# A change to a kernel

A Trainium2 kernel in Tile. Each change is traced through the code before it is run; then its result is given, and at the end why.

## The inputs

From the reference program:

~~~python
D_MODEL = 1024
BATCH = 1
SEQ = 1024
DEPTH = 1
GRID_W = 64
CTX_LEN = 256
RET_HEADS = 8
RET_DK = 64
RET_DV = 64
RET_W = RET_HEADS * RET_DK
RET_VW = RET_HEADS * RET_DV
RET_CHUNK = 128
NA_HEADS = 8
NA_DH = 64
NA_W = NA_HEADS * NA_DH
NA_WIN_H = 8
NA_WIN_W = 16
D_FF = 4 * D_MODEL
ROPE_BASE = 10000.0
EPS = 1e-6
NEG_INF = -1e30
IN_COLS = 2 * RET_W + 2 * RET_VW + 3 * NA_W + 2 * D_MODEL
SPLIT_AT = (RET_W, 2 * RET_W, 2 * RET_W + RET_VW, 2 * RET_W + 2 * RET_VW,
            2 * RET_W + 2 * RET_VW + NA_W, 2 * RET_W + 2 * RET_VW + 2 * NA_W,
            2 * RET_W + 2 * RET_VW + 3 * NA_W)
kernel_name = 'hybrid_retention_natten_dit_block'
_drawn_inputs = setup_inputs
def setup_inputs(seed: int = 0) -> dict:
    key = jax.random.key(seed)
    ks = jax.random.split(key, 18)
    def nrm(k, shape, s):
        return jax.random.normal(k, shape, jnp.float32) * s
    base_logit = jnp.asarray(np.log(2.0 ** (5 + np.arange(RET_HEADS)) - 1.0), jnp.float32)
    return {
        'x': nrm(ks[0], (BATCH, SEQ, D_MODEL), 1.0),
        'c': nrm(ks[1], (BATCH, D_MODEL), 1.0),
        'ctx': nrm(ks[2], (BATCH, CTX_LEN, D_MODEL), 1.0),
        'c_ctx': nrm(ks[3], (D_MODEL,), 1.0),
        'w_ada': nrm(ks[4], (DEPTH, D_MODEL, 6 * D_MODEL), 0.5 * D_MODEL ** -0.5),
        'b_ada': nrm(ks[5], (DEPTH, 6 * D_MODEL), 0.02),
        'norm_pre_mix': 1.0 + nrm(ks[6], (DEPTH, D_MODEL), 0.02),
        'norm_post_mix': 1.0 + nrm(ks[7], (DEPTH, D_MODEL), 0.02),
        'norm_pre_ffn': 1.0 + nrm(ks[8], (DEPTH, D_MODEL), 0.02),
        'norm_post_ffn': 1.0 + nrm(ks[9], (DEPTH, D_MODEL), 0.02),
        'w_in': nrm(ks[10], (DEPTH, D_MODEL, IN_COLS), D_MODEL ** -0.5),
        'ret_decay_logit': base_logit[None, None, :] + nrm(ks[11], (DEPTH, 2, RET_HEADS), 0.05),
        'w_ret_out': nrm(ks[12], (DEPTH, RET_VW, D_MODEL), RET_VW ** -0.5),
        'na_rpb': nrm(ks[13], (DEPTH, NA_HEADS, 2 * NA_WIN_H - 1, 2 * NA_WIN_W - 1), 0.02),
        'w_na_out': nrm(ks[14], (DEPTH, NA_W, D_MODEL), NA_W ** -0.5),
        'w_o': nrm(ks[15], (DEPTH, D_MODEL, D_MODEL), D_MODEL ** -0.5),
        'w_ff1': nrm(ks[16], (DEPTH, D_MODEL, D_FF), D_MODEL ** -0.5),
        'w_ff2': nrm(ks[17], (DEPTH, D_FF, D_MODEL), D_FF ** -0.5),
    }
def setup_inputs(seed=0):
    import zlib
    import numpy as np
    out = dict(_drawn_inputs(seed))
    spreads = {}
    factors = {'norm_pre_mix': 4.958,
     'norm_post_mix': 22.74,
     'norm_pre_ffn': 30.889,
     'norm_post_ffn': 32.518,
     'na_rpb': 30.199}
    for name, (base, spread) in spreads.items():
        noise = np.random.default_rng([zlib.crc32(name.encode()), seed]).standard_normal(out[name].shape)
        drawn = base * np.exp(spread * noise) if base else spread * noise
        out[name] = __import__('jax').numpy.asarray(drawn.astype(out[name].dtype))
    for name, factor in factors.items():
        out[name] = (out[name] * factor).astype(out[name].dtype)
    return out
~~~

## The kernel

This version passes the check below. Parts that the changes do not touch are left out, as marked.

~~~python
import itertools
from contextlib import ExitStack, nullcontext
import numpy as np
import concourse.bass as bass
import concourse.tile as tile
from concourse import mybir
from concourse.masks import make_identity
from concourse._compat import with_exitstack
F32 = mybir.dt.float32
F32R = mybir.dt.float32r
AF = mybir.ActivationFunctionType
ALU = mybir.AluOpType
I32 = mybir.dt.int32
PSUM = bass.MemoryType.PSUM
DRAM = bass.MemoryType.DRAM
D = 1024
N = 1024
NCTX = 256
H = 8
DH = 64
EPS = 1e-6
CH = 256
NC = N // CH
NEG = -1e30
NGB = 12
WO_AT = [7, 9, 11, 12]
GATE_AT = [-1 if i < 7 else round((i - 7) * 31 / (31 - 7)) for i in range(32)]
NA_AT = [-1, -1, 1, 2, 4, 5, 6, 7, 8, 10, 12, 14, 15, 15, 15, 15]
C_PD = 0
C_ND = 512
C_WI = 1024
C_WJ = 1280
C_SEL = 1284
C_BLK = 1286
C_MASK = 1288
C_COS = 2184
C_SIN = 3208
C_END = 4232
def shape_constants():
# ... lines 40 to 75 left out
    t[:, C_COS:C_COS + N] = np.tile(np.cos(ang).T, (4, 1))
    t[:, C_SIN:C_SIN + N] = np.tile(np.sin(ang).T, (4, 1))
    return t
@with_exitstack
def block_kernel(ctx: ExitStack, tc: tile.TileContext, x, c, ctx_in, c_ctx, w_ada, b_ada, n_pre_mix, n_post_mix,
# ... lines 81 to 83 left out
    class Pools:
        def __init__(self, stack, name, tags=(), side="left"):
            self.stack, self.name, self.side, self.pools = stack, name, side, {}
            for tag in tags:
                self.of(tag)
        def of(self, tag):
            if tag not in self.pools:
                self.pools[tag] = self.stack.enter_context(
                    tc.tile_pool(name=f"{self.name}_{tag}", bufs=1, side=self.side, reuse_waits="tile"))
            return self.pools[tag]
        def tile(self, shape, dt, name, tag=None, bufs=1):
            return self.of(tag or name).tile(shape, dt, name=name, tag=tag or name, bufs=bufs)
    def pool(stack, name, _, side="left", tags=()):
        return Pools(stack, name, tags, side)
    def behind(ins):
        return nullcontext() if ins is None else tc.issue_after(ins.ins)
    def bcast_rows(ap, n):
        return bass.AP(tensor=ap.tensor, offset=ap.offset, ap=[[0, 128], [1, n]])
    const = ctx.enter_context(tc.tile_pool(name="const", bufs=1))
    sbig, spre = ExitStack(), ExitStack()
    pre = pool(spre, "pre", 1, side="right", tags=("row",))
    def row():
        return pre.tile([128, N], F32, name="row", tag="row", bufs=3)
    big = pool(sbig, "big", 2, side="right", tags=("big0", "big1"))
    dram = ctx.enter_context(tc.tile_pool(name="dram", bufs=1, space=DRAM))
    ps = ctx.enter_context(tc.tile_pool(name="ps", bufs=1, space=PSUM))
    banks = {"mm": 2, "sloc": 2, "sctx": 1, "pt": 2, "po": 1}
    turn = itertools.cycle(("mm", "sloc", "mm", "sloc", "sctx"))
    def psum(tag):
        return ps.tile([128, 512], F32, name=tag, tag=tag, bufs=banks[tag])
    def acc():
        return psum(next(turn))
    ident = const.tile([128, 128], F32, name="ident")
    make_identity(nc, ident)
    small = const.tile([128, C_MASK - C_WI], F32, name="small")
# ... lines 119 to 122 left out
    def scratch(name, n, shape):
        return [dram.tile(shape, F32, name=f"{name}{k}") for k in range(n)]
# ... lines 125 to 130 left out
    ck_na = dram.tile([512, NCTX], F32, name="ck_na")
    toep = dram.tile([16 * 8, 8, 16, 24], F32, name="toep")
    toep1 = dram.tile([8, H, 31, 24], F32, name="toep1")
    grow = scratch("grow", 2, [1, D])
    arow = dram.tile([1, 4 * D], F32, name="arow")
    def split(hi_out, lo_out, src, hi_eng=None, lo_eng=None):
        first = (hi_eng or a.copy)(hi_out, src)
        (lo_eng or v).tensor_tensor(lo_out, src, hi_out.bitcast(F32), op=ALU.subtract)
        return first
    class Weights:
        def __init__(self, stack, name, raw, hi, lo, raw_pool=None, side="left"):
            self.pools = itertools.cycle([pool(stack, name, 1, side=side, tags=("raw", "hi", "lo"))] if isinstance(stack, ExitStack) else stack)
            self.bufs, self.name = (raw, hi, lo), name
            self.raw_pool = raw_pool or next(self.pools)
        def raw(self, k, n):
            return self.raw_pool.tile([128, k, n], F32, name=f"{self.name}raw", tag="raw", bufs=self.bufs[0])
        def load(self, src, k, n, lo_eng=None, halves=False, parts=1):
# ... lines 148 to 150 left out
            hi = p_.tile([128, k, n], F32R, name=f"{self.name}hi", tag="hi", bufs=self.bufs[1])
            lo = p_.tile([128, k, n], F32R, name=f"{self.name}lo", tag="lo", bufs=self.bufs[2])
            if halves:
                rv_ = raw[:].rearrange("p k (h two d) -> p two k h d", two=2, d=32)
                for s in range(2):
                    hv, lv = (t[:, :, s * 128:(s + 1) * 128].rearrange("p k (h d) -> p k h d", d=32) for t in (hi, lo))
                    split(hv, lv, rv_[:, s], lo_eng=lo_eng)
            else:
                for s in range(parts):
                    ks = slice(s * k // parts, (s + 1) * k // parts)
                    split(hi[:, ks], lo[:, ks], raw[:, ks], lo_eng=lo_eng)
            return hi, lo
    def mm3(ps, ks, l, r):
        for k in range(ks):
            lh, ll = l(0, k), l(1, k)
            rh, rl = r(0, k), r(1, k)
            pe.matmul(ps, lh, rh, start=(k == 0), stop=False)
            pe.matmul(ps, lh, rl, start=False, stop=False)
            pe.matmul(ps, ll, rh, start=False, stop=(k == ks - 1))
    chain = []
    def rsqrt(p, va, n, tag):
        it = p.tile([128, n], I32, name="it", tag=tag + "_i", bufs=2)
        v.tensor_scalar(it[:], va.bitcast(I32), 1, None, ALU.logical_shift_right)
        v.tensor_scalar(it[:], it[:], -1.0, 1597463007.0, ALU.mult, ALU.add)
        r = p.tile([128, n], F32, name="r", tag=tag + "_r", bufs=2)
        t = p.tile([128, n], F32, name="t", tag=tag + "_t", bufs=1)
        src = it[:].bitcast(F32)
        for _ in range(3):
# ... lines 179 to 184 left out
    def rstd_of(p, ss, n, tag):
        va = p.tile([128, n], F32, name="va", tag=tag + "_va", bufs=2)
        v.tensor_scalar(va[:], ss, 1.0 / D, EPS, ALU.mult, ALU.add)
        return rsqrt(p, va[:], n, tag)
    one = const.tile([128, 1], F32, name="one")
    v.memset(one[:], 1.0)
    oner = const.tile([128, 1], F32R, name="oner")
    v.tensor_copy(oner[:], one[:])
    vt = const.tile([128, 96], F32, name="vt")
    cs = const.tile([128, 8, 32], F32, name="cs")
    s1 = const.tile([128, 8, 2], F32, name="s1")
    b1 = const.tile([128, 8, 2], F32, name="b1")
    s2 = const.tile([128, 8], F32, name="s2")
    b2 = const.tile([128, 8], F32, name="b2")
    smid = ExitStack()
    mid = pool(smid, "mid", 1)
    lg = mid.tile([128, 2, H], F32, name="lg")
    lgs = mid.tile([128, H], F32, name="lgs")
    gch = mid.tile([128, H], F32, name="gch")
    kwt = mid.tile([128, H, 2, 2], F32, name="kwt")
    s0 = mid.tile([128, H, DH], F32, name="s0")
# ... lines 206 to 208 left out
    ctk = midc.tile([128, H, NCTX], F32R, name="ctk")
    ctv = midc.tile([128, 2, 512], F32, name="ctv")
    with ExitStack() as st:
        hT = [big.tile([128, 2, 8, 512], F32R, name="hT", tag=f"big{k}") for k in range(2)]
        hcp = pool(st, "hcp", 1)
        hc = hcp.tile([128, 2, 8, NCTX], F32R, name="hc")
        wp = Weights(st, "win", 3, 2, 2, side="right")
        def load_in(c0, **kw):
            return wp.load(w_in[0, :, c0:c0 + 256], 8, 256, **kw)
        sa = st.enter_context(ExitStack())
        pa = pool(sa, "pa", 1)
        def columns(pa, srcs, out):
            n = sum(src.shape[0] for src in srcs) // 128
            rows = pa.tile([n, 128], F32, name="rows", tag=f"rows{n}", bufs=1)
            r0 = 0
            for src in srcs:
                r1 = r0 + src.shape[0] // 128
                sy.dma_start(rows[r0:r1, :], src.rearrange("(k p) -> k p", p=128))
                r0 = r1
            pt0 = psum("pt")
            pe.transpose(pt0[:, :n], rows[:, :], ident[:n, :n])
            v.tensor_copy(out, pt0[:, :n])
        def loaded(src, t0, t1, tiles, after=None):
            for t in range(t0, t1):
                xt = row() if len(tiles) < 3 and src is x else pa.tile([128, D], F32, name="xt", tag="xt", bufs=7)
                with behind(after):
                    sy.dma_start(xt[:], src[0, t * 128:(t + 1) * 128, :])
                tiles.append(xt)
        def normed(tiles):
            n = len(tiles)
            ss = pa.tile([128, n], F32, name="ss", tag=f"ss{n}", bufs=2)
            for t, xt in enumerate(tiles):
                a.activation(hc[:, 1, 4:8, :].rearrange("p k n -> p (k n)"), xt[:], AF.Square, accum_out=ss[:, t:t + 1])
            r = rstd_of(pa, ss[:], n, f"x{n}")
            for t, xt in enumerate(tiles):
                v.tensor_scalar(xt[:], xt[:], r[:, t:t + 1], None, ALU.mult)
        xs, cxs, loads = [], [], []
        loaded(x, 0, 1, xs)
        columns(pa, (c[0], c_ctx, b_ada[0], n_pre_mix[0]), vt[:, 0:72])
        sy.dma_start(small[:], tab[:, C_WI:C_MASK])
        sg = pa.tile([128, 16], F32, name="sg")
# ... lines 250 to 253 left out
        def modulated(xs, f, hi, lo, m, lo_eng):
            w = len(xs) * 128
            pt = psum("pt")
            for t, xt in enumerate(xs):
                pe.transpose(pt[:, t * 128:(t + 1) * 128], xt[:, f * 128:(f + 1) * 128], ident[:])
            a.activation(hi, pt[:, :w], AF.Identity, bias=b1[:, f, m:m + 1], scale=s1[:, f, m:m + 1])
            hh = pa.tile([128, 512], F32, name="hh", tag="hh", bufs=2)
            v.tensor_scalar(hh[:, :w], pt[:, :w], s1[:, f, m:m + 1], b1[:, f, m:m + 1], ALU.mult, ALU.add)
            lo_eng.tensor_tensor(lo, hh[:, :w], hi.bitcast(F32), op=ALU.subtract)
        pcol = psum("po")[:, 0:32].rearrange("p (b m) -> p b m", m=2)
        def ada_first(p):
            ap_ = acc()
            k0, k1 = 2 * p, 2 * p + 2
            for j in range(2):
# ... lines 268 to 272 left out
                ev = prb.tile([128, 256], F32, name="ev", tag="kw", bufs=2)
# ... lines 274 to 301 left out
        def feature_major(w, lhs, half, to_ctx=False):
            p = acc()[:, :NCTX if to_ctx else 512]
            r = (lambda s, k: hc[:, s, k, :]) if to_ctx else (lambda s, k: hT[half][:, s, k, :])
            mm3(p[:], 8, lambda s, k: lhs(w[s], k), r)
            return p
        def token_major(w, t, to_ctx=False):
            p = acc()[:, :256]
            l = (lambda s, k: hc[:, s, k, t * 128:(t + 1) * 128]) if to_ctx else \
                (lambda s, k: hT[t // 4][:, s, k, (t % 4) * 128:(t % 4 + 1) * 128])
            mm3(p[:], 8, l, lambda s, k: w[s][:, k, :])
            return p
        def fm_lat(w, ch, dst, p_, scale=1.0, silu=False, blocks=False):
            for f in range(2):
                stg = row()
                for half in range(2):
                    p = feature_major(w, lambda t, k: t[:, k, f * 128:(f + 1) * 128], half)
                    so = stg[:, half * 512:(half + 1) * 512]
                    if blocks:
                        so = stg[:].rearrange("p (b r c) -> p r b c", r=16, b=8)[:, half * 8:(half + 1) * 8]
                        a.activation(so, p[:].rearrange("p (r b c) -> p r b c", r=8, b=8), AF.Copy, scale=scale)
                    elif silu:
                        sgm = prb.tile([128, 512], F32, name="sgm", tag="kw", bufs=2)
                        a.activation(sgm[:], p[:], AF.Sigmoid)
                        v.tensor_tensor(so, p[:], sgm[:], op=ALU.mult)
                    else:
                        a.activation(so, p[:], AF.Copy, scale=scale)
                sy.dma_start(dst[ch * 2 + f][:], stg[:])
        def fm_ctx(w, r0, p_):
            for f in range(2):
                p = feature_major(w, lambda t, k: t[:, k, f * 128:(f + 1) * 128], 0, True)
                stc = p_.tile([128, NCTX], F32, name="stc", tag="stc", bufs=2)
                a.copy(stc[:], p[:])
                sy.dma_start(ck_na[r0 + f * 128:r0 + (f + 1) * 128, :], stc[:])
        columns(pa, (n_pre_ffn[0], n_post_mix[0], n_post_ffn[0]), vt[:, 72:96])
        sa.close()
        pb = pool(st, "pb", 1)
        def ada_rest(n):
            ev = pb.tile([128, 512], F32, name="ev", tag="ev", bufs=1)
            for kb in range(2):
                w = wp.raw(4, 512)
                sy.dma_start(w[:], w_ada[0, kb * 512:(kb + 1) * 512, n * 512:(n + 1) * 512].rearrange("(k p) n -> p k n", p=128))
                for k in range(4):
                    s_ = cs[:, kb * 4 + k, 0:1]
                    if kb + k == 0:
                        v.tensor_scalar(ev[:], w[:, k, :], s_, None, ALU.mult)
                    else:
                        v.scalar_tensor_tensor(ev[:], w[:, k, :], s_, ev[:], ALU.mult, ALU.add)
            es = prb.tile([128, 2, 512], F32R, name="es", tag="kw", bufs=2)
            split(es[:, 0], es[:, 1], ev[:], lo_eng=g)
            pc = psum("po")[0:1, :]
            pe.matmul(pc, oner[:], es[:, 0], start=True, stop=False)
            pe.matmul(pc, oner[:], es[:, 1], start=False, stop=True)
            er = pb.tile([128, 512], F32, name="er", tag="ev", bufs=1)[0:1]
            a.copy(er, pc)
            sy.dma_start(arow[0:1, (n - 4) * 512:(n - 3) * 512], er)
            if n == 11:
                acol = pb.tile([128, 32], F32, name="acol")
# ... lines 359 to 369 left out
        z = pb.tile([128, 16], F32, name="z")
        sy.dma_start(z[:], bcast_rows(decay_logit, 16))
        zt = [pb.tile([128, 16], F32, name=f"zt{k}") for k in range(4)]
# ... lines 373 to 385 left out
        lgf = lg[:].rearrange("p d h -> p (d h)")
        v.tensor_tensor(lgf, z[:], zt[3][:], op=ALU.subtract)
        v.tensor_copy(lgs[0:64, :], lg[0:64, 0, :])
        v.tensor_copy(lgs[64:128, :], lg[64:128, 1, :])
# ... lines 390 to 395 left out
        zp = pre.tile([H, 31, 31], F32, name="zp", tag="row", bufs=3)
# ... lines 397 to 402 left out
        cos = pb.tile([128, N], F32, name="cos")
        sin = pb.tile([128, N], F32, name="sin")
# ... lines 405 to 407 left out
        def plain_fm(c0, dst, **kw):
            for ch in range(2):
                fm_lat(load_in(c0 + ch * 256), ch, dst, pb, **kw)
                ada_rest(adas.pop(0))
        def values(c0, dst, ctx_dst):
            for ch in range(2):
                w = load_in(c0 + ch * 256)
                for t in range(2):
                    p = token_major(w, t, True)
                    v.tensor_copy(ctx_dst[:, t, ch * 256:(ch + 1) * 256], p[:])
                stg = pb.tile([128, 8, 256], F32, name="stv", tag="stv", bufs=1)
                for t in range(8):
                    p = token_major(w, t)
                    a.copy(stg[:, t, :], p[:])
                sy.dma_start(dst[ch][:].rearrange("(t p) f -> p t f", p=128), stg[:])
        def roped(c0, dst, ctx_dst=None):
            for ch in range(2):
# ... lines 425 to 432 left out
                for half in range(2):
                    pa_ = feature_major(w, lambda t, k: t[:, k, 0:128], half)
                    pb_ = feature_major(w, lambda t, k: t[:, k, 128:256], half)
                    hs = slice(half * 512, (half + 1) * 512)
                    t13, t24 = (prb.tile([128, 2, 512], F32, name="tp", tag="kw", bufs=2) for _ in range(2))
# ... lines 438 to 441 left out
                    v.tensor_tensor(t4, pb_[:], cos[:, hs], op=ALU.mult)
                    g.tensor_tensor(o1[:, hs], t1, t2, op=ALU.subtract)
                    g.tensor_tensor(o2[:, hs], t3, t4, op=ALU.add)
                ada_rest(adas.pop(0))
# ... lines 446 to 450 left out
        craw = pb.tile([128, H, NCTX], F32, name="craw", tag="stv", bufs=1)
# ... lines 452 to 455 left out
        a.copy(ctf, cf)
        v.tensor_tensor(ctf[64:128], cf[64:128], ctf[64:128].bitcast(F32), op=ALU.subtract)
        plain_fm(2048, q_na, scale=0.125, blocks=True)
        crk = pb.tile([128, 2, 512], F32, name="crk")
        crv = pb.tile([128, 2, 512], F32, name="crv")
        roped(512, k_ret, crk)
        values(1024, v_ret, crv)
        for h in range(H):
            kw = pb.tile([128, 2, 2, DH], F32, name="kw", tag="kw", bufs=2)
# ... lines 465 to 475 left out
    def branch(p_, src, row, parts):
        yh = p_.tile([128, 4, N], F32R, name="yh", tag="yh", bufs=1)
        yl = p_.tile([128, 4, N], F32R, name="yl", tag="yl", bufs=1)
        for k, hs in itertools.product(range(len(src)), parts):
            yr = row(hs.stop - hs.start)
            last = sy.dma_start(yr[:], src[k][:, hs])
            split(yh[:, k, hs], yl[:, k, hs], yr[:])
        return yh, yl, last
    def ret_finish(p_, ob, va, done):
        r16 = rsqrt(p_, va[:].rearrange("p t h -> p (t h)"), 16, "h")
        ex = p_.tile([128, 8, 2, DH], F32, name="ex", tag="ex", bufs=1)
        mark = a.copy(ex[:].rearrange("p t h e -> p (t h) e"), r16[:].unsqueeze(2).broadcast_to([128, 16, DH]))
        for half in range(2):
            pt = psum("pt")
            for t in range(4):
                pe.transpose(pt[:, t * 128:(t + 1) * 128], ex[:, half * 4 + t].rearrange("p h e -> p (h e)"), ident[:])
            hs = slice(half * 512, (half + 1) * 512)
            v.tensor_tensor(ob[:, hs], ob[:, hs], pt[:], op=ALU.mult)
            done(ob, hs)
        return mark
    sy_ = ExitStack()
    with ExitStack() as sm:
        def load_twice(dst, src):
            for r in range(2):
                last = sy.dma_start(dst[r * 64:(r + 1) * 64, :], src)
            return last
        with ExitStack() as sn:
            wg = Weights(sn, "wg", 2, 2, 2, side="right")
            pn = pool(sn, "pn", 1)
            mask = pn.tile([128, 896], F32, name="mask")
# ... lines 506 to 508 left out
            for hp in range(4):
                vl = pn.tile([128, 8, 128], F32, name="vl", tag="vl", bufs=2)
# ... lines 511 to 513 left out
                for h in (2 * hp, 2 * hp + 1):
                    tt = pn.tile([128, 16, 24], F32, name="tt", tag="tt", bufs=2)
# ... lines 516 to 518 left out
                    for tag, c0, b0, nb in (("tb0", 384, 1, 2), ("tb", 0, 0, 3), ("tb7", 640, 0, 2)):
                        tb = pn.tile([128, nb * 128], F32, name="tb", tag=tag, bufs=2)
# ... lines 521 to 526 left out
                for hf in range(2):
                    for h, tbs, qs, ks in heads:
                        src = slice((h % 2) * 64, (h % 2 + 1) * 64), slice(hf * 512, (hf + 1) * 512)
                        kf = pn.tile([128, 512], F32, name="kf", tag="qf", bufs=4)
                        qf = pn.tile([128, 512], F32, name="qf", tag="qf", bufs=4)
                        load_twice(kf, k_na[hp][src])
                        load_twice(qf, q_na[hp][src])
                        qh = pn.tile([128, 512], F32R, name="qh", tag="qh", bufs=4)
                        ql = pn.tile([128, 512], F32R, name="ql", tag="ql", bufs=4)
                        kk = pn.tile([128, 512], F32R, name="kk", tag="kk", bufs=4)
                        a.copy(kk[:], kf[:])
                        v.tensor_tensor(kk[64:128], kf[64:128], kk[64:128].bitcast(F32), op=ALU.subtract)
                        split(qh[:], ql[:], qf[:])
                        qs.append((qh, ql))
                        ks.append(kk)
                yt = pn.tile([128, N], F32, name="yt", tag="yt", bufs=1)
                for cb in range(8):
                    if cb % 4 == 0:
                        po = psum("po")
                    k0 = max(cb - 1, 0)
                    nb = min(cb + 1, 7) - k0 + 1
                    nk = nb * 128
                    cuts = [(b // 4, b % 4, n) for b, n in ([(k0, 4 - k0), (4, k0 + nb - 4)] if k0 < 4 < k0 + nb else [(k0, nb)])]
                    sc = psum("sctx")
                    pr = []
                    for e, (h, tbs, qs, ks) in enumerate(heads):
                        sl = psum("sloc")
                        q_ = [q[:, (cb % 4) * 128:(cb % 4 + 1) * 128] for q in qs[cb // 4]]
                        tb = tbs[0 if cb == 0 else (2 if cb == 7 else 1)]
                        for s in range(2):
                            pe.matmul(sc[:, e * 256:(e + 1) * 256], q_[s], ctk[:, h, :], start=(s == 0), stop=(s == 1))
# ... lines 558 to 562 left out
                        mc = pn.tile([128, 4], F32, name="mc", tag="mc", bufs=6)
                        p_ = pn.tile([128, 640], F32, name="p_", tag="p", bufs=4)
# ... lines 565 to 574 left out
                    for e in range(2):
# ... lines 576 to 578 left out
                        pl = pn.tile([128, 384], F32, name="pl", tag="pl", bufs=3)
# ... lines 580 to 586 left out
                    pcs = pn.tile([128, 512], F32, name="pcs", tag="pcs", bufs=2)
                    a.copy(pcs[:], ptc[:])
                    o_ = (cb % 4) * 128
                    for t in range(nb + 2):
                        for e in range(2):
                            h = 2 * hp + e
                            if t < nb:
                                l, r = vl[:, k0 + t, e * 64:(e + 1) * 64], pls[e][:, t * 128:(t + 1) * 128]
                            else:
                                l = ctv[:, t - nb, h * 64:(h + 1) * 64]
                                r = pcs[:, (e * 2 + t - nb) * 128:(e * 2 + t - nb + 1) * 128]
                            last = pe.matmul(po[e * 64:(e + 1) * 64, o_:o_ + 128], l, r, start=(t == 0), stop=(t == nb + 1))
                    steps.append(last)
                    if cb % 4 == 3:
                        yv = yt[:].rearrange("p (r b c) -> p b r c", r=16, b=8)[:, cb - 3:cb + 1]
                        v.tensor_copy(yv, po[:].rearrange("p (b r c) -> p b r c", b=4, r=16))
                sy.dma_start(y_na[hp][:], yt[:])
            unit = 0
            for f, halves in [(f, (0, 1)) for f in range(NGB)] + [(f, (h,)) for h in range(2) for f in range(NGB, 16)]:
                w = wg.load(w_in[0, :, 3584 + f * 128:3584 + (f + 1) * 128], 8, 128, lo_eng=g)
                for half in halves:
                    hs = slice(half * 512, (half + 1) * 512)
                    stg = pn.tile([128, 512], F32, name="stg", tag="stg", bufs=3)
                    p = psum("mm")
                    at = GATE_AT[unit]
                    unit += 1
                    with behind(steps[at] if at >= 0 else None):
                        mm3(p[:], 8, lambda s, k: w[s][:, k, :], lambda s, k: hT[half][:, s, k, :])
                    a.copy(stg[:], p[:])
                    g.dma_start(gates[f * 2 + half][:], stg[:])
# ... lines 617 to 620 left out
        with ExitStack() as sr:
# ... lines 622 to 624 left out
            pnt = pr_.tile([128, 1024], F32, name="pnt")
            pdt, ndt = pnt[:, 0:512], pnt[:, 512:1024]
            def ret_load(hp):
                p_ = (pre, pra)[hp % 2]
                fs = []
                for h in (2 * hp, 2 * hp + 1):
                    kf = p_.tile([128, N], F32, name="kf", tag="row", bufs=3)
                    with behind(yn[2] if hp > 1 else None):
                        load_twice(kf, k_ret[h // 4][(h % 4) * 64:(h % 4 + 1) * 64, :])
                    fs.append(kf)
                rv = p_.tile([128, 8, 128], F32, name="rv", tag="row", bufs=3)
                sy.dma_start(rv[:], v_ret[hp // 2][:].rearrange("(t p) f -> p t f", p=128)[:, :, (hp % 2) * 128:(hp % 2 + 1) * 128])
                qkt = prq.tile([128, 6, N], F32R, name="qkt", tag=f"qkt{hp % 2}", bufs=1)
                qfs = []
                for h in (2 * hp, 2 * hp + 1):
                    qf = prq.tile([128, N], F32, name="qf", tag=f"qf{hp % 2}", bufs=2)
# ... lines 641 to 643 left out
            def ret_prepare(hp, rv, fs, qfs, qkt):
                hd = []
                for e in range(2):
# ... lines 647 to 649 left out
                    kw = prb.tile([128, NC, 2, 2, DH], F32, name="kw", tag="kw", bufs=2)
# ... lines 651 to 663 left out
                    rs = pr_.tile([128, NC, DH], F32, name="rs", tag="rs", bufs=4)
# ... lines 665 to 674 left out
                    a.copy(kk, kf[:])
                    g.tensor_tensor(kk[64:128], kf[64:128], kk[64:128].bitcast(F32), op=ALU.subtract)
                    split(qh, ql, qf[:])
                    wq = pr_.tile([128, CH], F32, name="wq", tag="wq", bufs=2)
# ... lines 679 to 681 left out
                    dt = pr_.tile([128, 512], F32, name="dt", tag="dt", bufs=4)
                    dt2 = pr_.tile([128, 512], F32, name="dt2", tag="dt2", bufs=1)
# ... lines 684 to 688 left out
            def ret_compute(hp, rv, hd):
                ob = pna.tile([128, N], F32, name="ob", tag="ob", bufs=2)
                gr = pr_.tile([128, N], F32, name="gr", tag="gr", bufs=2)
                with behind(yn[2]):
                    sy.dma_start(gr[:], g_ret[hp][:])
                va = pna.tile([128, 8, 2], F32, name="va", tag="va", bufs=2)
                for ci in range(NC):
                    if ci % 2 == 0:
                        po = psum("po")
                    cs_ = slice(ci * CH, (ci + 1) * CH)
                    sms = []
                    for qh, ql, kk, qd, dt, rs in hd:
# ... lines 701 to 705 left out
                        sd = pr_.tile([128, 512], F32, name="sd", tag="sd", bufs=4)
# ... lines 707 to 710 left out
                    for s in range(3):
                        for e in range(2):
                            qh, ql, kk, qd, dt, rs = hd[e]
                            if s == 0:
                                l, r = rs[:, ci, :], qd[:, cs_]
                            else:
                                l, r = rv[:, ci * 2 + s - 1, e * DH:(e + 1) * DH], sms[e][:, (s - 1) * CH:s * CH]
                            pe.matmul(po[e * 64:(e + 1) * 64, o_:o_ + CH], l, r, start=(s == 0), stop=(s == 2))
                    if ci % 2 == 1:
                        hs = slice((ci - 1) * CH, (ci + 1) * CH)
                        o2 = pr_.tile([128, 512], F32, name="o2", tag="o2", bufs=2)
                        a.activation(o2[:], po[:], AF.Square, scale=0.125)
                        a.activation(ob[:, hs], po[:], AF.Copy, scale=0.125)
                        g.tensor_tensor(ob[:, hs], ob[:, hs], gr[:, hs], op=ALU.mult)
                        pms = psum("pt")
# ... lines 726 to 731 left out
            yn = branch(pna, y_na, lambda n: pna.tile([128, n], F32, name="yr", tag="yr", bufs=3),
                        (slice(0, 512), slice(512, 1024)))
            with behind(yn[2]):
                sy.dma_start(pnt[:], tab[:, C_PD:C_PD + 1024])
            heads = {0: ret_prepare(0, *loads[0])}
            loads[1] = ret_load(1)
            outs = {}
            for hp in range(4):
# ... lines 740 to 744 left out
                if hp < 3:
                    ret_finish(pna, *outs[hp], lambda ob, hs: sy.dma_start(y_ret[hp][:, hs], ob[:, hs]))
        spre.close()
        wp = Weights(sy_, "wm", 2, 2, 2, side="right")
        py = pool(sy_, "py", 1, side="right", tags=("yh", "yl"))
        yr_ = branch(py, y_ret, lambda n: prb.tile([128, n], F32, name="yr", tag="kw", bufs=2), (slice(0, N),))
        last = ret_finish(pna, *outs[3], lambda ob, hs: split(yr_[0][:, 3, hs], yr_[1][:, 3, hs], ob[:, hs]))
        for f in range(8):
            w = wn.load(w_na_out[0, :, f * 128:(f + 1) * 128], 4, 128, lo_eng=g)
            for half in range(2):
                hs = slice(half * 512, (half + 1) * 512)
                p = psum("mm")
                with behind(marks[NA_AT[f * 2 + half]] if NA_AT[f * 2 + half] >= 0 else None):
                    mm3(p[:], 4, lambda s_, k: w[s_][:, k, :], lambda s_, k: yn[s_][:, k, hs])
                mo = pna.tile([128, 512], F32, name="mo", tag="mo", bufs=2)
                a.copy(mo[:], p[:])
                sy.dma_start(m_na[f * 2 + half][:], mo[:])
    smid.close()
    rawp = pool(ctx, "rawp", 1, tags=("raw",))
    big = pool(ctx, "big2", 2, tags=("big0", "big1"))
    mg = [big.tile([128, 2, 8, 512], F32R, name="mg", tag=f"big{k}") for k in range(2)]
    merged = []
    with sy_:
        pg = pool(sy_, "pg", 1)
        for f in range(8):
            w = wp.load(w_ret_out[0, :, f * 128:(f + 1) * 128], 4, 128, lo_eng=g)
            for half in range(2):
                hs = slice(half * 512, (half + 1) * 512)
                gg = pg.tile([128, 3, 512], F32, name="gg", tag="gg", bufs=4)
                for b in range(2):
                    sy.dma_start(gg[:, b], gates[(1 - b) * 16 + f * 2 + half][:])
                sy.dma_start(gg[:, 2], m_na[f * 2 + half][:])
                with behind(last):
                    a.activation(gg[:, 0:2], gg[:, 0:2], AF.Sigmoid)
                g.tensor_tensor(gg[:, 2], gg[:, 2], gg[:, 0], op=ALU.mult)
                p = acc()
                mm3(p[:], 4, lambda s_, k: w[s_][:, k, :], lambda s_, k: yr_[s_][:, k, hs])
                m = pg.tile([128, 512], F32, name="m", tag="m", bufs=2)
                v.tensor_tensor(m[:], p[:], gg[:, 1], op=ALU.mult)
                v.tensor_tensor(m[:], m[:], gg[:, 2], op=ALU.add)
                merged.append(split(mg[half][:, 0, f, :], mg[half][:, 1, f, :], m[:]))
        wraw = []
        for k in range(2):
            wr = rawp.tile([128, 2, D], F32, name="wr", tag="raw", bufs=2)
            sy.dma_start(wr[:], w_o[0, k * 256:(k + 1) * 256, :].rearrange("(k p) n -> p k n", p=128))
            wraw.append(wr)
    K2, EARLY = 4, 4
    hid_d, c12_d = scratch("hid_d", 16, [128, 2 * N]), scratch("c12_d", EARLY, [128, 512])
    wfa = pool(ctx, "wfa", 1, side="right", tags=("hi", "lo"))
    php = pool(ctx, "php", 1, tags=("hp",))
    s_tops = ExitStack()
    def less(out_, x, y):
        v.tensor_tensor(out_, x, y, op=ALU.subtract)
    def product(p, w, i, rhs):
        mm3(p[:], K2, lambda s_, k: w[s_][:, i, k * 128:(k + 1) * 128], lambda s_, k: rhs[:, s_, k, :])
        return p
    def blocks(raw):
        return raw[:].rearrange("p (h k) (f n) -> p f h k n", h=2, f=2)
    def sums(raw):
        r11, r12, r21, r22 = (blocks(raw)[:, f, h] for f in range(2) for h in range(2))
        v.tensor_tensor(r22, r21, r22, op=ALU.add)
        v.tensor_tensor(r21, r11, r21, op=ALU.subtract)
        v.tensor_tensor(r11, r22, r11, op=ALU.subtract)
        v.tensor_tensor(r12, r12, r11, op=ALU.subtract)
    def parts(p_):
        return [p_.tile([128, 4, 512], F32R, name=f"wf{o}", tag=o) for o in ("hi", "lo")]
    def part_sums(raw, p_):
        gb = parts(p_)
        split(*(t[:].rearrange("p (f hk) (n) -> p f hk n", f=2) for t in (g_[:].rearrange("p b (k n) -> p (b k) n", n=128) for g_ in gb)),
              raw[:].rearrange("p hk (f n) -> p f hk n", f=2))
        return gb
    def ff1_raw(j):
        raw = rawp.tile([128, 8, 256], F32, name="wfraw", tag="raw", bufs=2)
        sy.dma_start(raw[:], w_ff1[0, :, j * 256:(j + 1) * 256].rearrange("(k p) n -> p k n", p=128))
        return raw
    with ExitStack() as s:
        po = pool(s, "po", 1)
        spw = ExitStack()
        pw = pool(spw, "pw", 1, side="right", tags=[f"{o}{k}" for k in range(7, -1, -1) for o in ("hi", "lo")])
        wo = []
        for k in range(8):
            if k % 2 == 0 and k >= 4:
                wr = rawp.tile([128, 2, D], F32, name="wr", tag="raw", bufs=2)
                sy.dma_start(wr[:], w_o[0, k * 128:(k + 2) * 128, :].rearrange("(k p) n -> p k n", p=128))
                wraw.append(wr)
            wo.append([pw.tile([128, D], F32R, name=f"wo_{o}", tag=f"{o}{k}") for o in ("hi", "lo")])
            with behind(merged[WO_AT[k]] if k < len(WO_AT) else None):
                split(wo[k][0][:], wo[k][1][:], wraw[k // 2][:, k % 2], lo_eng=(v, g)[k % 2])
        g1 = po.tile([128, D], F32, name="g1")
        sy.dma_start(g1[:], bcast_rows(grow[0][0], D))
        b_1 = big.tile([128, 2, 2, K2, 512], F32R, name="b_1", tag="big0")
        def rows(t, xn):
            grp, t4 = divmod(t, 4)
            xt = po.tile([128, D], F32, name="xt", tag="xt", bufs=2)
            sy.dma_start(xt[:], x[0, t * 128:(t + 1) * 128, :])
            pp = []
            ss = po.tile([128, 4], F32, name="ss", tag="ss", bufs=3)
            for cc in range(2):
                p = acc()
                mm3(p[:], 8, lambda s_, k: mg[grp][:, s_, k, t4 * 128:(t4 + 1) * 128],
                    lambda s_, k: wo[k][s_][:, cc * 512:(cc + 1) * 512])
                jk = po.tile([128, 512], F32, name="jk", tag="jk", bufs=1)
                a.activation(jk[:], p[:], AF.Square, accum_out=ss[:, cc:cc + 1])
                pp.append(p)
            v.tensor_tensor(ss[:, 2:3], ss[:, 0:1], ss[:, 1:2], op=ALU.add)
            r = rstd_of(po, ss[:, 2:3], 1, "y")
            x1 = po.tile([128, D], F32, name="x1", tag="x1", bufs=2)
            for cc in range(2):
                hs = slice(cc * 512, (cc + 1) * 512)
                v.scalar_tensor_tensor(x1[:, hs], pp[cc][:], r[:], g1[:, hs], ALU.mult, ALU.mult)
            v.tensor_tensor(x1[:], x1[:], xt[:], op=ALU.add)
            sy.dma_start(x1_d[t // 2][(t % 2) * 128:(t % 2 + 1) * 128, :], x1[:])
            a.activation(xt[:], x1[:], AF.Square, accum_out=ss[:, 3:4])
            r2 = rstd_of(po, ss[:, 3:4], 1, "z")
            a.activation(xn, x1[:], AF.Copy, scale=r2[:])
        turns = [None]
        def turned(fs, xns, dst, n):
            per = 512 // n
            for i in range(0, len(fs), per):
                pt = psum(("pt", "po", "pt")[(i // per) % 3])
                for q in range(per):
                    for t, xn in enumerate(xns):
                        turns[0] = pe.transpose(pt[:, q * n + t * 128:q * n + (t + 1) * 128], xn[:, fs[i + q] * 128:(fs[i + q] + 1) * 128], ident[:])
                for q in range(per):
                    f = fs[i + q]
                    a.activation(dst(i + q), pt[:, q * n:(q + 1) * n], AF.Identity, bias=b2[:, f:f + 1], scale=s2[:, f:f + 1])
        xs = [php.tile([128, 2, D], F32, name="xn", tag="hp", bufs=2) for _ in range(2)]
        for t in range(4):
            rows(t, xs[t // 2][:, t % 2])
        xns = [xs[t // 2][:, t % 2] for t in range(4)]
        for u in range(2):
            for i in range(2):
                hh = po.tile([128, 2, 512], F32, name="hh", tag="hh", bufs=1)
                turned([u * 4 + i * 2 + k for k in range(2)], xns, lambda k: hh[:, k], 512)
                split(b_1[:, u, 0, i * 2:i * 2 + 2, :], b_1[:, u, 1, i * 2:i * 2 + 2, :], hh[:])
        def fill_load(j):
            raw = rawp.tile([128, 2, 8, 128], F32, name="wfraw", tag="raw", bufs=2)
            for i in range(2):
                sy.dma_start(raw[:, i], w_ff1[0, :, (j + i) * 256:(j + i) * 256 + 128].rearrange("(k p) n -> p k n", p=128))
            return raw
        def fill_split(raw, p_):
            ga = parts(p_)
            split(*(t[:].rearrange("p b (k n) -> p b k n", k=4) for t in ga), raw[:].rearrange("p i (h k) n -> p (i h) k n", h=2))
            return ga
        xs = [php.tile([128, 2, D], F32, name="xn", tag="hp", bufs=2) for _ in range(2)]
        cols = [slice(u * 256, (u + 1) * 256) for u in range(2)]
        b1s = [[[b_1[:, q, i, :, cols[u]].bitcast(F32) for i in range(2)] for q in range(2)] for u in range(2)]
        def turn_back(u):
            th = rawp.tile([128, 2, 4, 256], F32, name="th", tag="raw", bufs=2)
            xns = [xs[u][:, i] for i in range(2)]
            turned([4, 5, 6, 7], xns, lambda k: th[:, 0, k], 256)
            turned([0, 1, 2, 3], xns, lambda k: th[:, 1, k], 256)
            return th[:, 0], th[:, 1]
        def third_sum(u):
            q = po.tile([128, 4, 256], F32, name="q3", tag="hh", bufs=1)
            less(q[:], q22[u], q1[u])
            return q[:]
        def first_sum(u):
            less(q1[u], q1[u], b1s[u][0][0])
            less(q1[u], q1[u], b1s[u][0][1])
        def second_sum(u):
            if u == 0:
                q2.append(php.tile([128, 2, 4, 256], F32, name="q2", tag="hp", bufs=2))
            less(q2[0][:, u], q22[u], q1[u])
        def cut(t, u, q):
            split(t[:, 0, :, cols[u]], t[:, 1, :, cols[u]], q)
        q22, q1, q2 = [None] * 2, [None] * 2, []
        for t in range(4, 6):
            rows(t, xs[0][:, t % 2])
        fills = [fill_split(fill_load(0), wfa)]
        raw = fill_load(2)
        rows(6, xs[1][:, 0])
        q22[0], q1[0] = turn_back(0)
        rows(7, xs[1][:, 1])
        spw.close()
        wfc = pool(ctx, "wfc", 1, side="right", tags=("hi", "lo"))
        tops = pool(s_tops, "tops", 1, side="right", tags=("t1", "t2", "t4"))
        b_2 = big.tile([128, 2, 2, K2, 512], F32R, name="b_2", tag="big1")
        t1, t2, t4 = (tops.tile([128, 2, K2, 512], F32R, name=n) for n in ("t1", "t2", "t4"))
        t3, b22 = b_2[:, 0], b_2[:, 1]
        with behind(chain[-2]):
            q3 = third_sum(0)
        with behind(chain[-1]):
            fills.append(fill_split(raw, wfc))
            cut(b22, 0, q22[0])
            cut(t3, 0, q3)
        raws = [ff1_raw(0)]
        q22[1], q1[1] = turn_back(1)
        for j in range(EARLY):
            ga, i = fills[j // 2], j % 2 * 2
            st = [po.tile([128, D], F32, name="st", tag=tag, bufs=2)[:, 0:512] for tag in ("xt", "x1")]
            a.copy(st[0], product(acc(), ga, i, b_1[:, 0])[:])
            g.dma_start(c12_d[j][:], st[0])
            with behind(turns[0] if j == EARLY - 1 else None):
                p = product(acc(), ga, i + 1, b_1[:, 1])
            with behind(chain[-1]):
                v.tensor_tensor(st[1], st[0], p[:], op=ALU.add)
            a.activation(st[1], st[1], AF.Relu)
            a.activation(st[1], st[1], AF.Square)
            g.dma_start(hid_d[j][:, 0:512], st[1])
        with behind(chain[-1]):
            sums(raws[0])
            q3 = third_sum(1)
            cut(b22, 1, q22[1])
            cut(t3, 1, q3)
            gb0 = part_sums(raws[0], wfa)
            for u in range(2):
                first_sum(u)
                cut(t1, u, q1[u])
                second_sum(u)
            for u in range(2):
                cut(t2, u, q2[0][:, u])
    wfb = pool(ctx, "wfb", 1, tags=("hi", "lo"))
    turn8 = itertools.cycle(("mm", "sloc", "pt", "mm", "sloc", "pt", "sctx", "po"))
    for u in range(2):
        q = q2[0][:, u]
        for part in b1s[u][1]:
            less(q, q, part)
        split(t4[:, 0, :, cols[u]], t4[:, 1, :, cols[u]], q)
    raws.append(ff1_raw(1))
    raw = rawp.tile([128, 4, 4, 128], F32, name="wfraw", tag="raw", bufs=2)
# ... lines 966 to 970 left out
    for j in range(16):
        early = j < EARLY
        hp = php.tile([128, 2, 2, 512], F32, name="hp", tag="hp", bufs=2)
# ... lines 974 to 976 left out
        if early:
            gb = gb0
            if j > 0:
                raw = raws[1] if j == 1 else ff1_raw(j)
                sums(raw)
                gb = part_sums(raw, (wfa, wfc)[j % 2])
        else:
            raw = ff1_raw(j)
            ga = parts(next(wpool))
# ... lines 986 to 990 left out
        def bank():
            return psum(next(turn8))
        def add(out_, x, p, op=ALU.add):
            v.tensor_tensor(out_, x, p[:], op=op)
        if not early:
            a.copy(c12, product(bank(), ga, 0, b_1[:, 0])[:])
# ... lines 997 to 1006 left out
        add(c12, c12, p3)
        p4 = product(bank(), *((a22, j) if early else (ga, 2)), t4)
        add(c21, c21, p4, ALU.subtract)
        hf = hp[:].rearrange("p f t n -> p (f t n)")
        hf = hf[:, 512 * early:]
# ... lines 1012 to 1015 left out
    with ExitStack() as s:
        pf = pool(s, "pf", 1, side="right")
        y2t = pf.tile([128, 8, D], F32, name="y2t")
        g2 = pf.tile([128, D], F32, name="g2")
        sy.dma_start(g2[:], bcast_rows(grow[1][0], D))
        for blkn in range(8):
            hid = []
            hd = big.tile([128, 2, 2, 2, N], F32R, name="hd", tag=f"big{blkn % 2}")
            for i in range(2):
                hr = php.tile([128, 2, N], F32, name="hr", tag="hp", bufs=2)
# ... lines 1026 to 1029 left out
            for cc in range(2):
                raw = rawp.tile([128, 4, 512], F32, name="wfraw", tag="raw", bufs=2)
# ... lines 1032 to 1035 left out
            for t in range(8):
                if blkn == 7:
                    if t % 2 == 0:
                        x1s = rawp.tile([128, 2, D], F32, name="x1s", tag="raw", bufs=2)
                        sy.dma_start(x1s[:], x1_d[t // 2][:].rearrange("(k p) n -> p k n", p=128))
                    if not group:
                        ss = pf.tile([128, 2, 2], F32, name="ss", tag="ss", bufs=3)
                    group.append((t, x1s[:, t % 2]))
                for cc in range(2):
                    hs = slice(cc * 512, (cc + 1) * 512)
                    p = psum(next(turn8))
                    mm3(p[:], 4, lambda s_, k: hid[k][:, s_, t * 128:(t + 1) * 128], lambda s_, k: w2[cc][s_][:, k, :])
                    if blkn == 0:
                        a.copy(y2t[:, t, hs], p[:])
                    else:
                        v.tensor_tensor(y2t[:, t, hs], y2t[:, t, hs], p[:], op=ALU.add)
                    if blkn == 7:
                        jk = pf.tile([128, 512], F32, name="jk", tag="jk", bufs=2)
                        a.activation(jk[:], y2t[:, t, hs], AF.Square, accum_out=ss[:, cc, len(group) - 1:len(group)])
                        g.tensor_tensor(y2t[:, t, hs], y2t[:, t, hs], g2[:, hs], op=ALU.mult)
                if blkn == 7 and (len(group) == 2 or t >= 6):
                    n = len(group)
                    v.tensor_tensor(ss[:, 0, :n], ss[:, 0, :n], ss[:, 1, :n], op=ALU.add)
                    r = rstd_of(pf, ss[:, 0, :n], n, f"o{n}")
                    for i, (t_, x1) in enumerate(group):
                        for cc in range(2):
                            hs = slice(cc * 512, (cc + 1) * 512)
                            v.scalar_tensor_tensor(x1[:, hs], y2t[:, t_, hs], r[:, i:i + 1], x1[:, hs], ALU.mult, ALU.add)
                            sy.dma_start(out[0, t_ * 128:(t_ + 1) * 128, hs], x1[:, hs])
                    group = []
_INS = ['x', 'c', 'ctx', 'c_ctx', 'w_ada', 'b_ada', 'norm_pre_mix', 'norm_post_mix', 'norm_pre_ffn', 'norm_post_ffn',
        'w_in', 'ret_decay_logit', 'w_ret_out', 'na_rpb', 'w_na_out', 'w_o', 'w_ff1', 'w_ff2']
_OUTS = [((1, 1024, 1024), 'float32')]
def kernel(**inputs):
# ... lines 1070 to 1077 left out
    for name, arr in host:
        arrays[f"in_{name}_dram"] = arr
        args.append(nc.dram_tensor(f"in_{name}_dram", arr.shape, _mybir.dt.from_np(arr.dtype), kind="ExternalInput").ap())
    for i, (shape, dtype) in enumerate(_OUTS):
        dt = _mybir.dt.from_np(_np.dtype(dtype))
        args.append(nc.dram_tensor(f"out_{i}_dram", shape, dt, kind="ExternalOutput").ap())
    with _tile.TileContext(nc, schedule_with_timeline_sim=True) as tc:
        block_kernel(tc, *args)
    r = _run(nc, [arrays], core_ids=[0])
    got = tuple(r.results[0][f"out_{i}_dram"] for i in range(len(_OUTS)))
    return got[0]
~~~

## The check

Each version is built for the chip and then run in the instruction-level simulator with its race detector on. The run must end, and the outputs must be finite and agree with the reference within bounds. A version can fail by a data race, a semaphore race, a deadlock, NaN or inf, wrong values, a read of memory that it has not written, or a refusal by the build. The simulator fills memory that was never written with NaN and refuses most reads of bytes that still belong to an earlier tile. Tile gives a tile its slot at its first write; tiles of one tag take their slots in the order in which the code first writes them, while other ready work may be reordered; a deadlock over slots is found when the kernel is built.

## Change 1, to the kernel above

~~~diff
--- before.py
+++ after.py
@@ -794,7 +794,7 @@
     php = pool(ctx, "php", 1, tags=("hp",))
     s_tops = ExitStack()
     def less(out_, x, y):
-        v.tensor_tensor(out_, x, y, op=ALU.subtract)
+        return v.tensor_tensor(out_, x, y, op=ALU.subtract)
     def product(p, w, i, rhs):
         mm3(p[:], K2, lambda s_, k: w[s_][:, i, k * 128:(k + 1) * 128], lambda s_, k: rhs[:, s_, k, :])
         return p
@@ -897,8 +897,7 @@
             return th[:, 0], th[:, 1]
         def third_sum(u):
             q = po.tile([128, 4, 256], F32, name="q3", tag="hh", bufs=1)
-            less(q[:], q22[u], q1[u])
-            return q[:]
+            return q[:], less(q[:], q22[u], q1[u])
         def first_sum(u):
             less(q1[u], q1[u], b1s[u][0][0])
             less(q1[u], q1[u], b1s[u][0][1])
@@ -923,7 +922,7 @@
         t1, t2, t4 = (tops.tile([128, 2, K2, 512], F32R, name=n) for n in ("t1", "t2", "t4"))
         t3, b22 = b_2[:, 0], b_2[:, 1]
         with behind(chain[-2]):
-            q3 = third_sum(0)
+            q3, _ = third_sum(0)
         with behind(chain[-1]):
             fills.append(fill_split(raw, wfc))
             cut(b22, 0, q22[0])
@@ -944,9 +943,10 @@
             g.dma_start(hid_d[j][:, 0:512], st[1])
         with behind(chain[-1]):
             sums(raws[0])
-            q3 = third_sum(1)
+            q3, last = third_sum(1)
             cut(b22, 1, q22[1])
             cut(t3, 1, q3)
+        with behind(last):
             gb0 = part_sums(raws[0], wfa)
             for u in range(2):
                 first_sum(u)
~~~

### Trace

1. Hunks in order.
 - `less` now returns its vector instruction.
 - `third_sum` returns a pair: the view `q[:]` (pool `po`, tag `hh`, bufs=1) and that instruction.
 - The u=0 call unpacks to `q3, _`.
 - The u=1 call unpacks to `q3, last`. The first block, under `behind(chain[-1])`, now ends after `cut(t3, 1, q3)`. The rest (`part_sums(raws[0], wfa)`, `first_sum`, `cut(t1...)`, `second_sum`, `cut(t2...)`) goes under `behind(last)`.
 - No shape, PSUM bank or tag changes.

2. Do the new return values fit their users? `cut(t3, 0, q3)` and `cut(t3, 1, q3)` still receive the view, because both callers unpack. `first_sum` and `second_sum` ignore `less`'s return. `behind` takes `ins.ins`, and `last` is an instruction object of the kind `split` already returns for use with `behind`. The old `last` from `ret_finish` was used in the `gg` sigmoid loop, which is already traced. Names are sound.

3. What does `behind(last)` order? It adds a no-sync edge to `last` from each instruction traced in the block on the vector engine. ScalarE copies in the splits get no edge. So every vector instruction of `part_sums`, `first_sum`, `second_sum` and the cuts must now follow the subtraction `less(q, q22[1], q1[1])`.

4. What does `last` need? It reads `q22[1]` and `q1[1]`, both views of `th` from `turn_back(1)`: `th = rawp.tile([128, 2, 4, 256], ..., tag="raw", bufs=2)`. It also writes the single `hh` slot, freed once `cut(t3, 0, q3)` has read the first q3. That cut is earlier and independent of the new block.

5. Slots of `rawp` tag `raw`, two in all, in first-write order after the `wr` tiles:
 - `fill_load(0)`: slot A, freed by `fill_split(..., wfa)`.
 - `fill_load(2)`: slot B, freed by `fill_split(raw, wfc)`.
 - th0 from `turn_back(0)`: needs a slot, takes A.
 - `raws[0] = ff1_raw(0)`: takes B once `fill_split(raw, wfc)` has read it.
 - th1 from `turn_back(1)`: needs th0 or raws[0] released.

 The order could be A/B swapped, but the count stands: th1 is the fifth tile, and th0 and raws[0] are the two before it.

6. When is th0 released? Its readers are `third_sum(0)`, `cut(b22, 0, q22[0])`, then `first_sum(0)` (in place on `q1[0]`), `cut(t1, 0, q1[0])` and `second_sum(0)`, which reads `q22[0]` and `q1[0]`. The last three are traced in the new block; `first_sum(0)` and `second_sum(0)` are vector instructions. All of these vector accesses must follow `last`.

7. When is raws[0] released? `sums(raws[0])` sits in the first block, behind `chain[-1]` only. The remaining reader is `part_sums(raws[0], wfa)`. It calls `split` with no `lo_eng`, so `(lo_eng or v).tensor_tensor(lo_out, src, ...)` runs on vector and reads raws[0]. That instruction now has the edge to `last` too.

8. Could the old code escape? There `part_sums` was only behind `chain[-1]`. With `sums(raws[0])` done, and the `wfa` hi/lo slots freed by the j=0 and j=1 products of `fills[0]`, the split could be scheduled ahead of `third_sum(1)`. That frees B, th1 gets its slot, and `third_sum(1)` follows. `first_sum(0)` and `second_sum(0)` could also go early. No data dependency runs from `part_sums(raws[0])` to th1, so the passing code had a valid order even though the text names `third_sum(1)` first.

9. With the change, the cycle follows. The first write of th1 (the ScalarE activation in `turned`) waits for th0 or raws[0]. Release of raws[0] waits for the vector half of `part_sums`, and release of th0 waits for `first_sum(0)`/`second_sum(0)`. All of them wait for `last`, and `last` reads th1. Could a third slot exist? `tag="raw", bufs=2` on every `rawp` request, and `Pools.of` keeps one pool per tag: no.

10. Remaining places: does the early loop depend on this? For j=0..3 it uses `fills`, `b_1`, `po` tags `xt`/`x1`, and DRAM; its edge `behind(turns[0])` at j=3 names the last transpose of `turn_back(1)`. None of it touches the `raw` tag or frees a raw slot, so it cannot break the cycle. Parts of `rsqrt`, where `chain` is filled, are left out; the cycle contains no `chain` edge, so this does not matter.

11. Weighing: data dependencies stay tracked by Tile, so the moved ordering edge threatens neither race nor values. The single fault is the slot cycle between th1, `last` and the readers of raws[0] and th0. It holds on every schedule, and slot deadlocks are found when the kernel is built. Forecast: a deadlock at build.

Verdict before the run: it deadlocks (chance of passing: 4 in 100).

### Result

The version deadlocked.

~~~text
DeadlockException: Deadlock detected!
Tile po_9868 (needed by I-9869, InstMatmult from kernel.py::867) is waiting for a slot of tag 'po' (without tag= or offset=, a tile's tag is its name) of pool 'ps' (bufs=1); all of that tag's slots are held by po_9854.
Tile th_9846 (needed by I-9852, InstActivation from kernel.py::870) is waiting for a slot of tag 'raw' of pool 'rawp_raw' (bufs=2); all of that tag's slots are held by th_9673, wfraw_9844.
If the tiles on a line above must be live at the same time, raise bufs= for their tag or give some of them another tag.
  line 1084, in kernel: with _tile.TileContext(nc, schedule_with_timeline_sim=True) as tc:
~~~

## Trying a fix

Step 9 found this cycle: th_9846 is th1, th_9673 is th0, and wfraw_9844 is raws[0], the two holders of tag 'raw' (bufs=2); po_9868 merely queues behind po_9854. One holder must lose its edge to `last`; moving `part_sums` frees raws[0] with one line.

~~~diff
--- before.py
+++ after.py
@@ -947,6 +947,6 @@
             cut(b22, 1, q22[1])
             cut(t3, 1, q3)
+            gb0 = part_sums(raws[0], wfa)
         with behind(last):
-            gb0 = part_sums(raws[0], wfa)
             for u in range(2):
                 first_sum(u)
~~~

`part_sums` again waits only for `chain[-1]`, `sums(raws[0])` and the `wfa` slots, which the j=0 and j=1 products free without th1. Then th1 takes the slot of raws[0], `last` runs, and the sums behind it release th0 for raws[1]. Data dependencies stay tracked. The remaining risk is a PSUM or `po` slot wait that needs th0 earlier; the passing version makes that unlikely. Chance of passing: 90 in 100.

The patched version passed the check.

The run confirms that giving `part_sums` back its old edge is enough to release a slot; the patched version was not run on a chip. It cures the fault, but gives up part of the change: the vector half of `part_sums` may again precede `last`. "One holder must lose its edge to `last`" is too strong, since the message also offers more `bufs` or another tag. No other printed place needs mending.

## Why change 1 failed

The deciding rule comes from the message and from the check's terms: a tile needs a free slot of its tag at its first write, so at least one holder's last reader has to be able to run without that write. Before the change, the vector readers of both holders stood behind `chain[-1]` or, for `third_sum(0)`, `chain[-2]`, and none of them behind `third_sum(1)`, so they could run before it and free a slot.

On a chip. The build stops while the instructions are being ordered, so no program exists and nothing reaches a chip.

The trace in hindsight. The forecast was right, by the real cause. Steps 5, 6, 7 and 9 decided it, and they hold: counted from `fill_load(0)`, th1 is the fifth `raw` tile. The trace did not foresee the blocked `po` bank, which follows from the same wait: its tile cannot be evacuated into th1. Step 8 gave two ways in which the old order could escape; the patched version restores the first, through `part_sums`, and passes. Step 10 set aside the unseen part of `rsqrt`, and the slots named in the message need no `chain` edge.

To carry over. When an ordering edge is moved onto an instruction that reads a tile, list the tiles that hold the slots of that tile's tag when it is first written, and, if no slot is free, check that at least one can be released without any instruction placed behind the edge.
